# A change to a kernel

A Trainium2 kernel in Tile. Each change is traced through the code before it is run; then its result is given, and at the end why.

## The inputs

From the reference program:

~~~python
D_MODEL = 1024
BATCH = 1
SEQ = 512
DEPTH = 1
D_MIX = D_MODEL
W_CONF = D_MIX // 4
W_POOL = D_MIX // 4
W_SCONV = D_MIX // 4
W_ATTN = D_MIX - W_CONF - W_POOL - W_SCONV
CONF_WIDTH = 31
POOL_WINDOWS = (2, 4, 8, 16)
POOL_GROUP = W_POOL // len(POOL_WINDOWS)
SCONV_WIDTH = 3
ATTN_HEAD_DIM = 64
ATTN_HEADS = W_ATTN // ATTN_HEAD_DIM
ATTN_BLOCK = 128
SPLIT_SIZES = (W_CONF, W_CONF, W_POOL, W_SCONV, W_SCONV, W_SCONV, W_ATTN, W_ATTN, W_ATTN)
D_IN = sum(SPLIT_SIZES)
PEER_HEADS = 8
PEER_NKEYS = 128
PEER_EXPERTS = PEER_NKEYS * PEER_NKEYS
PEER_DKEY = 256
PEER_TOPK = 16
PEER_CHUNK = 128
DEEPNORM_ALPHA = (2 * DEPTH) ** 0.25
DEEPNORM_BETA = (8 * DEPTH) ** -0.25
LN_EPS = 1e-5
kernel_name = "hybrid_headgroup_peer_deepnorm"
_first_inputs = setup_inputs
_narrow_inputs = setup_inputs
~~~

The reference program's inputs, by name, type and shape:

~~~text
x: float32 [1, 512, 1024]
w_in: float32 [1, 1024, 2304]
conv_a_w: float32 [1, 31, 256]
conv_a_b: float32 [1, 256]
norm_a_g: float32 [1, 256]
norm_a_b: float32 [1, 256]
pool_w: float32 [1, 4, 64, 64]
pool_scale: float32 [1, 256]
conv_c_w: float32 [1, 3, 256]
w_out: float32 [1, 1024, 1024]
ln1_g: float32 [1, 1024]
ln1_b: float32 [1, 1024]
peer_wq: float32 [1, 1024, 2048]
peer_keys: float32 [1, 8, 2, 128, 128]
peer_u: float32 [1, 16384, 1024]
peer_v: float32 [1, 16384, 1024]
ln2_g: float32 [1, 1024]
ln2_b: float32 [1, 1024]
~~~

## The kernel

This version passes the check below. Parts that the changes do not touch are left out, as marked.

~~~python
from collections import deque
from contextlib import ExitStack
import numpy as np
import concourse.bass as bass
import concourse.tile as tile
from concourse import mybir
from concourse._compat import with_exitstack
F32 = mybir.dt.float32
FR = mybir.dt.float32r
F16 = mybir.dt.float16
BF = mybir.dt.bfloat16
I32 = mybir.dt.int32
U32 = mybir.dt.uint32
AF = mybir.ActivationFunctionType
OP = mybir.AluOpType
AX = mybir.AxisListType
PSUM = bass.MemoryType.PSUM
# ... lines 18 to 20 left out
T = 512
D = 1024
NI = 128
NB = T // 128
NH = 8
TOPK = 16
WINDOWS = (2, 4, 8, 16)
ROWLEN = [TOPK // (a + 1) for a in range(TOPK)]
START = np.concatenate([[0], np.cumsum(ROWLEN)[:-1]]).astype(np.float32)
NCAND = int(sum(ROWLEN))
ROWGROUPS = []
for _a in range(TOPK):
    if ROWGROUPS and ROWGROUPS[-1][2] == ROWLEN[_a]:
        ROWGROUPS[-1][1] += 1
    else:
        ROWGROUPS.append([_a, 1, ROWLEN[_a]])
SPT = 128
ND = T - SPT
HALF = SPT % 128 == 64
GSCALE = 4096.0
SG = 32
TG = 512 // SG
NG = ND // TG
# ... lines 44 to 50 stand in the diff
    ident = np.eye(128, dtype=np.float32)
    ntri = -(p[:, None] >= p[None, :]).astype(np.float32)
    mneg = (p[:, None] >= p[None, :]).astype(np.float32) * np.float32(NEG)
    nones = -np.ones((128, 128), np.float32)
    mean = np.full((128, 128), 1.0 / 256, np.float32)
    icnt = np.zeros((128, 2, 16), np.float32)
# ... lines 57 to 67 left out
    where, o = {}, 0
    for k, a in parts.items():
        where[k] = (o, a.shape[1])
        o += a.shape[1]
    return np.ascontiguousarray(np.concatenate(list(parts.values()), axis=1)), where
CST, WHERE = constants()
NCS = WHERE["start"][0]
@with_exitstack
def hybrid_kernel(ctx, tc, cst, xT, x, w_in, conv_a, vec_a, pool_w, conv_c, w_out, ln,
                  wq, keysT, uT, u, v, out, dbg=None):
    nc = tc.nc
    dbg = dbg or {}
    act, dve, pe, pool, sp = nc.scalar, nc.vector, nc.tensor, nc.gpsimd, nc.sync
    ctx.enter_context(tc.manual_schedule())
    const = ctx.enter_context(tc.tile_pool(name="const", bufs=1))
    wts = ctx.enter_context(tc.tile_pool(name="wts", bufs=1))
    xtp = ctx.enter_context(tc.tile_pool(name="xtp", bufs=1))
    psw = ctx.enter_context(tc.tile_pool(name="psw", bufs=2, space=PSUM))
# ... lines 86 to 104 stand in the diff
        pe.matmul(ps, lh, rh, start=start, stop=False)
        pe.matmul(ps, lh, rl, start=False, stop=False)
        pe.matmul(ps, ll, rh, start=False, stop=stop)
    def mm8(ps, w, xs, cols):
        for k in range(8):
            three_pass(ps, (w[0][:, k, :], w[1][:, k, :]), (xs[0][:, k, cols], xs[1][:, k, cols]), k == 0, k == 7)
# ... lines 111 to 113 left out
    one = const.tile([128, 1], F32, name="one")
# ... lines 115 to 117 left out
    i1T = const.tile([128, ND], F16, name="i1T")
    i2T = const.tile([128, ND], F16, name="i2T")
    gTh = const.tile([128, ND], F16, name="gTh")
    gTl = const.tile([128, ND], F16, name="gTl")
    idx0 = const.tile([128, 128], I32, name="idx0")
    gs0 = const.tile([128, 128], F32, name="gs0")
    x1T = (xtp.tile([128, 8, T], FR, name="x1Th"), xtp.tile([128, 8, T], FR, name="x1Tl"))
# ... lines 125 to 128 left out
        gs1 = const.tile([128, 64], F32, name="gs1")
    qctx = ctx.enter_context(ExitStack())
    qsp = qctx.enter_context(tc.tile_pool(name="qsp", bufs=2, side="right"))
    with ExitStack() as fctx:
        mx = fctx.enter_context(tc.tile_pool(name="mx", bufs=1))
        mixps = fctx.enter_context(ExitStack())
# ... lines 135 to 148 stand in the diff
        load_x(0)
        fetch(0)
        for k in range(1, 8):
            load_x(k)
        split(xr[:, 0, :], xh[:, 0, :], xl[:, 0, :])
# ... lines 154 to 176 stand in the diff
        ready(1)
        dve.memset(eps, EPS)
        dve.memset(one, 1.0)
        dve.tensor_copy(ident, cut("ident"))
        identb = mx.tile([128, 128], BF, name="identb")
        dve.tensor_copy(identb, cut("ident"))
        mneg = mx.tile([128, 128], BF, name="mneg")
# ... lines 184 to 187 left out
        dve.tensor_copy(dstart, cut("dstart"))
        ntri, nones, meanm = cut("ntri"), cut("nones"), cut("mean")
        icnt = cut("icnt").rearrange("p (c t) -> p c t", c=2)
        fills = deque()
        def fill(n):
            for _ in range(n):
# ... lines 194 to 218 stand in the diff
        OFF = [0, 512, 1024, 896]
        NK = [512, 384, 256, 128]
        att = {}
        def attn_z(h):
            c, hp = divmod(h, 2)
            rows = slice(64 * hp, 64 * hp + 64)
            z = fps.tile([128, 3 * 512], F32, name="z", bufs=1)
            for b in range(NB):
                zb = z[:, OFF[b]:OFF[b] + NK[b]]
                pe.matmul(zb, kT[rows, c, 128 * b:128 * b + 128], qT[rows, c, 128 * b:T],
                          start=b < 3, stop=False, skip_group_check=True)
                pe.matmul(zb[:, :128], identb, mneg, start=False, stop=True, skip_group_check=True)
            za = z[:, :1280]
            ab = mx.tile([128, 1280], F32, name="ab", bufs=1)
# ... lines 233 to 243 stand in the diff
                for j in range(b + 1, NB):
                    pe.matmul(zb[:, 128 * (j - b):], nones, s[:, OFF[j]:OFF[j] + NK[j]],
                              start=False, stop=j == NB - 1, skip_group_check=True)
            w = mx.tile([128, 1280], F32, name="ab", bufs=1)
            act.activation(w, z[:, :1280], AF.Exp)
            att[h] = w
        def attn_o(h):
            c, hp = divmod(h, 2)
# ... lines 252 to 258 stand in the diff
                    o = OFF[j] + 128 * (b - j)
                    pe.matmul(av[rows, 128 * b:128 * b + 128], vt[:, j, 64 * h:64 * h + 64], w[:, o:o + 128],
                              start=j == 0, stop=j == b)
            if hp == 1:
                copy_act(qT[:, c, :], av)
        ua = mx.tile([128, 2, 30 + T], F32, name="ua")
# ... lines 265 to 276 stand in the diff
                if j == 0:
                    dve.tensor_scalar(a, src, w, va[:, 0, c:c + 1], op0=OP.mult, op1=OP.add)
                elif j == 1:
                    dve.tensor_scalar(a, src, w, None, op0=OP.mult)
                else:
                    dve.scalar_tensor_tensor(a, src, w, a, op0=OP.mult, op1=OP.add)
            for j in range(31):
                fills.append(lambda j=j: tap(j))
            fills.append(lambda: dve.tensor_tensor(out=hA[:, c, :], in0=hA[:, c, :], in1=hB[:, c, :], op=OP.add))
# ... lines 286 to 312 stand in the diff
                fills.append(lambda: dve.tensor_tensor(out=dst[r, d:], in0=src[r, d:], in1=src[r, :L - d], op=OP.add))
            def finish(r, s, w):
                t16 = mx.tile([128, 16], F32, name="t16", bufs=2)
                fills.append(lambda: dve.scalar_tensor_tensor(pooled[r, c, 16:], s[r, 32:], 1.0 / w, p[r, 32:],
                                                              op0=OP.mult, op1=OP.subtract))
                fills.append(lambda: dve.tensor_tensor(out=t16[r], in0=s[r, 16:32], in1=icnt[r, c, :], op=OP.mult))
                fills.append(lambda: sub(pooled[r, c, :16], t16[r], p[r, 16:32]))
            every = slice(0, 128)
            a, b = sums
            dbl(a, p, 1, every)
            if c == 0:
                dbl(b, a, 2, up)
            else:
                dbl(b, a, 2, every)
                dbl(a, b, 4, every)
                dbl(b, a, 8, up)
            finish(dn, a, WINDOWS[2 * c])
            finish(up, b, WINDOWS[2 * c + 1])
        def pool_mix(c):
            pm = fps.tile([128, T], F32, name="b", bufs=3)
# ... lines 333 to 387 stand in the diff
        sq = [mx.tile([128, T], F32, name="sg", bufs=2) for c in range(2)]
# ... lines 389 to 401 stand in the diff
        ys = [hA[:, 0, :], hA[:, 1, :], pooled[:, 0, :], pooled[:, 1, :], ut[:, 0, 2:], ut[:, 1, 2:], qT[:, 0, :], qT[:, 1, :]]
        if "y" in dbg:
            for k in range(8):
                sp.dma_start(dbg["y"][:, k], ys[k])
        mixps.close()
        fps = fctx.enter_context(tc.tile_pool(name="fps", bufs=1, space=PSUM))
        lr = mx.tile([128, 4, D], F32, name="bigh")
        xb = mx.tile([128, 4, D], F32, name="bigl")
        for b in range(NB):
            sp.dma_start(xb[:, b, :], x[128 * b:128 * b + 128, :])
            if b == 0:
                sp.dma_start(lr[:, 0:2, :], ln[0:2].rearrange("a (o d) -> o a d", o=1).to_broadcast([128, 2, D]))
        hps = [0, 1]
        hraw = {h: load_raw(wq[h]) for h in (0, 1, 2)}
        hw = {}
        korder = (6, 7, 4, 2, 3, 5, 0, 1)
        def mix_out(b):
            s = slice(128 * b, 128 * b + 128)
            r = lr[:, 2 + b % 2, :]
            st = mx.tile([128, 2, 6], F32, name="st", bufs=2)
            for hf in range(2):
                cc = slice(512 * hf, 512 * hf + 512)
                ps = fps.tile([128, 512], F32, name="b", bufs=6)
                for i, k in enumerate(korder):
                    pe.matmul(ps, ys[k][:, s], wo[:, k, cc], start=i == 0, stop=i == 7)
                dve.scalar_tensor_tensor(r[:, cc], xb[:, b, cc], ALPHA, ps, op0=OP.mult, op1=OP.add)
                dve.bn_stats(st[:, hf, :], r[:, cc])
            mv = mx.tile([128, 2], F32, name="mv", bufs=2)
            dve.bn_aggr(mv, st.rearrange("p a b -> p (a b)"))
            sd = mx.tile([128, 1], F32, name="sd", bufs=2)
            act.activation(sd, mv[:, 1:2], AF.Sqrt, bias=eps)
            dve.scalar_tensor_tensor(r, r, mv[:, 0:1], lr[:, 0, :], op0=OP.subtract, op1=OP.mult)
# ... lines 434 to 441 left out
        def turn_x(b, x1):
            for q in range(2):
                ps = fps.tile([128, 4, 128], F32, name="b", bufs=6)
# ... lines 445 to 447 left out
                hi = x1T[0][:, 4 * q:4 * q + 4, 128 * b:128 * b + 128]
                copy_act(hi, ps)
                sub(x1T[1][:, 4 * q:4 * q + 4, 128 * b:128 * b + 128], ps, hi.bitcast(F32))
        hq = {}
        def q_half(h, hf):
            if hf == 0:
                hq[h] = fps.tile([128, T], F32, name="b", bufs=6)
            cc = slice(256 * hf, 256 * hf + 256)
            mm8(hq[h][:, cc], hw[h], x1T, cc)
# ... lines 457 to 462 left out
        for h in hps:
            hw[h] = split_w(hraw[h])
# ... lines 465 to 471 left out
        qTs = []
        for h in hps:
            q = qsp.tile([128, T], F32, name="qs", bufs=2)
            copy_act(q, hq[h])
            qTs.append(q)
    mp = ctx.enter_context(tc.tile_pool(name="mp", bufs=1))
    ring = mp.tile([128, RB, ND], F32, name="ring")
    usplit, uraw, gl = {}, {}, {}
    ucount = [0, 0]
    def u_load(b):
# ... lines 482 to 490 stand in the diff
        mm8(ps, usplit.pop(b), x1T, slice(SPT, T))
        if b < RAMP:
            gl[b] = ring[:, SG + b, :]
        else:
            gl[b] = mp.tile([128, ND], F32, name="gl", bufs=2)
        act.activation(gl[b], ps, AF.Gelu_apprx_tanh)
    with ExitStack() as rctx:
        fps = rctx.enter_context(tc.tile_pool(name="rps", bufs=1, space=PSUM))
        rt = rctx.enter_context(tc.tile_pool(name="rt", bufs=1, side="right"))
        keys = rt.tile([128, 16, 128], F32, name="keys")
        sp.dma_start(keys, keysT)
        bsA = rt.tile([128, NB, NH, TOPK], F32, name="bsA")
        i1A = rt.tile([128, NB, NH, TOPK], F32, name="i1A")
        i2A = rt.tile([128, NB, NH, TOPK], F32, name="i2A")
        pkz = [rt.tile([128, NB, TOPK + 1], F32, name=f"pkz{i}") for i in range(2)]
        i2z = [rt.tile([128, NB, TOPK + 1], F32, name=f"i2z{i}") for i in range(2)]
        for t in pkz + i2z:
            pool.memset(t[:, :, 0:1], 0.0)
        tops = {}
        def scores(hp, q):
            ps = fps.tile([128, NB, 128], F32, name="b", bufs=6)
            for b in range(NB):
                pe.matmul(ps[:, b, :], q[:, 128 * b:128 * b + 128], keys[:, hp, :], start=True, stop=True)
            sc = rt.tile([128, NB, 128], F32, name="sc", bufs=2)
            copy_act(sc, ps)
            if "sc" in dbg:
                sp.dma_start(dbg["sc"][:, hp], sc)
            return sc
        def top16(val, idx, src):
            for r8 in range(2):
                s8 = slice(8 * r8, 8 * r8 + 8)
# ... lines 522 to 528 left out
        def route_a(hp, sc):
            h, half = divmod(hp, 2)
            if half == 0:
                tops[h] = (rt.tile([128, 2, NB, TOPK], F32, name="s_top", bufs=2),
                           rt.tile([128, 2, NB, TOPK], U32, name="i_top", bufs=2))
# ... lines 534 to 542 stand in the diff
            cand = rt.tile([128, NB, NCAND], F32, name="cand", bufs=2)
            for a, n, m in ROWGROUPS:
                s0 = int(START[a])
                pool.tensor_tensor(
                    out=cand[:, :, s0:s0 + n * m].rearrange("p t (a b) -> p t a b", a=n),
                    in0=s_top[:, 0, :, a:a + n][:, :, :, None].to_broadcast([128, NB, n, m]),
                    in1=s_top[:, 1, :, None, :m].to_broadcast([128, NB, n, m]), op=OP.add)
            for i, z in enumerate((pkz[h % 2], i2z[h % 2])):
                pool.tensor_tensor(out=dl[:, i], in0=z[:, :, 1:], in1=z[:, :, :TOPK], op=OP.subtract)
            pool.tensor_tensor(out=dl[:, 0], in0=dl[:, 0], in1=dstart[:, None, :].to_broadcast([128, NB, TOPK]), op=OP.add)
            return dl, cand
        def lookup(val, table, delta):
            ge = rt.tile([128, NB, TOPK, TOPK], F16, name="ge", bufs=2)
            dve.tensor_tensor(out=ge, in0=val[:, :, None, :].to_broadcast([128, NB, TOPK, TOPK]),
                              in1=table[:, None].to_broadcast([128, NB, TOPK, TOPK]), op=OP.is_ge)
            pr = rt.tile([128, NB, TOPK, TOPK], F32, name="pr", bufs=2)
            pool.tensor_tensor(out=pr, in0=ge, in1=delta[:, :, :, None].to_broadcast([128, NB, TOPK, TOPK]), op=OP.mult)
            return pr.rearrange("p t a s -> p t s a")
        def add_up(dst, pr):
            with nc.allow_low_precision(reason="whole numbers below 2**14"):
                dve.tensor_reduce(out=dst, in_=pr, axis=AX.X, op=OP.add)
        def route_c(h, dl, cand):
# ... lines 565 to 571 stand in the diff
            add_up(pki, pr)
            sti = rt.tile([128, NB, TOPK], I32, name="sti", bufs=2)
            dve.tensor_scalar(sti, pki, 63, None, op0=OP.bitwise_and)
            i1i = rt.tile([128, NB, TOPK], I32, name="i1i", bufs=2)
# ... lines 576 to 590 stand in the diff
                nh[0] += 1
        def wq_load(hp):
            if hp < 16:
# ... lines 594 to 641 stand in the diff
        act.activation(gm, gm, AF.Exp)
        sm = rt.tile([128, NB * NH], F32, name="sm")
# ... lines 644 to 649 stand in the diff
        if "g" in dbg:
            sp.dma_start(dbg["g"], gA)
            sp.dma_start(dbg["i1"], i1v)
            sp.dma_start(dbg["i2"], i2v)
        b0 = SPT // 128
        for src, kind in ((i1v, 0), (i2v, 1), (gA, 2)):
            ps = fps.tile([128, T], F32, name="b", bufs=6)
            for b in range(b0, NB):
                pe.transpose(ps[:, 128 * b:128 * b + 128], src[:, b, :], ident)
            if kind < 2:
                copy_act((i1T, i2T)[kind], ps[:, SPT:])
            else:
                gf = rt.tile([128, ND], F32, name="gf")
                copy_act(gf, ps[:, SPT:], scale=GSCALE)
                copy_act(gTh, gf)
                sub(gTl, gf, gTh)
        dve.scalar_tensor_tensor(idx0, i1v[:, 0, :], 128.0, i2v[:, 0, :], op0=OP.mult, op1=OP.add)
        dve.tensor_copy(gs0, gA[:, 0, :])
        if HALF:
            ix = rt.tile([128, 128], I32, name="ix")
            dve.scalar_tensor_tensor(ix, i1v[:, 1, :], 128.0, i2v[:, 1, :], op0=OP.mult, op1=OP.add)
            for hf in range(2):
                sp.dma_start(idx1[64 * hf:64 * hf + 64, :], ix[:64, 64 * hf:64 * hf + 64])
                sp.dma_start(gs1[64 * hf:64 * hf + 64, :], gA[:64, 1, 64 * hf:64 * hf + 64])
    qctx.close()
    if "noexp" in dbg:
        return
    pacc = ctx.enter_context(tc.tile_pool(name="pacc", bufs=1, space=PSUM))
    mp2 = ctx.enter_context(tc.tile_pool(name="mp2", bufs=1))
    tiles = []
    t0 = SPT
    while t0 < T:
        n = min(128, T - t0)
        tiles.append((t0, n, [pacc.tile([128, 512], F32, name=f"acc{t0}_{hf}") for hf in range(2)]))
        t0 += n
    def g_hot(q, tg):
        s = slice(tg * TG, tg * TG + TG)
        n4 = TG // 4
        def four(t):
            return t[:, s].rearrange("p (g f) -> p g f", f=4)[:, :, None, :]
        B = mp2.tile([128, n4, 128, 4], F16, name="ohB", bufs=2)
        A = mp2.tile([128, n4, SG, 4], F16, name="ohA", bufs=2)
        Ah = mp2.tile([128, n4, SG, 4], F16, name="ohAh", bufs=2)
        Al = mp2.tile([128, n4, SG, 4], F16, name="ohAl", bufs=2)
        def one():
            dve.tensor_tensor(out=A, in0=four(i1T).to_broadcast([128, n4, SG, 4]),
                              in1=iota[:, None, SG * q:SG * q + SG, :].to_broadcast([128, n4, SG, 4]), op=OP.is_equal)
            dve.tensor_tensor(out=B, in0=four(i2T).to_broadcast([128, n4, 128, 4]),
                              in1=iota[:, None].to_broadcast([128, n4, 128, 4]), op=OP.is_equal)
        def two():
            dve.tensor_tensor(out=Ah, in0=A, in1=four(gTh).to_broadcast([128, n4, SG, 4]), op=OP.mult)
            dve.tensor_tensor(out=Al, in0=A, in1=four(gTl).to_broadcast([128, n4, SG, 4]), op=OP.mult)
        return one, two, (q, tg, B, Ah, Al)
    def g_mm(q, tg, B, Ah, Al):
        ps = psw.tile([128, TG, SG], F32, name="w")
        for t in range(TG):
            g, f = divmod(t, 4)
            pe.matmul(ps[:, t, :], B[:, g, :, f], Ah[:, g, :, f], start=True, stop=False)
            pe.matmul(ps[:, t, :], B[:, g, :, f], Al[:, g, :, f], start=False, stop=True)
        i = 0
        while i < SG:
            s = (SG * q + i) % RB
            n = min(SG - i, RB - s)
            copy_act(ring[:, s:s + n, tg * TG:tg * TG + TG].rearrange("p s t -> p t s"), ps[:, :, i:i + n],
                     scale=1.0 / GSCALE)
            i += n
    vraw, vsp, A2, af = {}, {}, {}, {}
    def v_load(b):
        if b < NI:
            vraw[b] = load_raw(v[128 * b:128 * b + 128, :].rearrange("p (a c) -> p a c", a=8))
    def v_split(b):
        if b < NI:
            vh = mp2.tile([128, D], FR, name="vh", bufs=2)
            vl = mp2.tile([128, D], FR, name="vl", bufs=2)
            split(vraw.pop(b).rearrange("p a c -> p (a c)"), vh, vl)
            vsp[b] = (vh, vl)
    def a_mul(b):
        if b < NI:
            af[b] = mp2.tile([128, ND], F32, name="af", bufs=2)
            dve.tensor_tensor(out=af[b], in0=gl.pop(b), in1=ring[:, b % RB, :], op=OP.mult)
            A2[b] = mp2.tile([128, 2 * ND], FR, name="A2", bufs=2)
            copy_act(A2[b][:, :ND], af[b])
    def a_low(b):
        if b < NI:
            a, f = A2[b], af.pop(b)
            if HALF:
                sub(a[:, ND:ND + 64], f[:, ND - 64:], a[:, ND - 64:ND].bitcast(F32))
            m = ND // 128 * 128
            sub(a[:, 2 * ND - m:], f[:, :m], a[:, :m].bitcast(F32))
    def v_block(b):
        (vh, vl), a = vsp.pop(b), A2.pop(b)
        for t0, n, acc in tiles:
# ... lines 742 to 775 left out
            t = wts.tile([128, 8, 128], F32, name="wraw", bufs=3).rearrange("p a c -> p (a c)")
# ... lines 777 to 782 left out
        for hf in range(2):
            cc = slice(512 * hf, 512 * hf + 512)
            dve.scalar_tensor_tensor(r[:n, cc], x1[:n, cc], ALPHA, f[hf], op0=OP.mult, op1=OP.add)
        for hf in range(2):
# ... lines 787 to 792 left out
    def finish_b(key):
        r, mv, sd, n = fin[key]
        dve.scalar_tensor_tensor(r[:n], r[:n], mv[:n, 0:1], lnp[0][:n], op0=OP.subtract, op1=OP.mult)
        dve.reciprocal(sd[:n], sd[:n])
    def finish_c(key):
        r, mv, sd, n = fin.pop(key)
        for hf in range(2):
            cc = slice(512 * hf, 512 * hf + 512)
            dve.scalar_tensor_tensor(r[:n, cc], r[:n, cc], sd[:n], lnp[1][:n, cc], op0=OP.mult, op1=OP.add)
            sp.dma_start(out[key:key + n, cc], r[:n, cc])
    facc = mp2.tile([128, D], F32, name="facc")
    sparse, gq = deque(), deque()
    units = [(0, idx0, gs0, x1s, 128)]
    W = 32
    for i, idx, gs, xs, n in units:
        for g in range(n // W + 1):
            for j in range(W):
                if g * W < n:
                    gq.append(("u", i, idx, W * g + j))
                    sparse.append((1, lambda i=i, idx=idx, xs=xs, j=W * g + j: sparse_u(i, idx, xs, j)))
                if g > 0:
                    gq.append(("v", i, idx, W * (g - 1) + j))
                    sparse.append((1, lambda i=i, idx=idx, j=W * (g - 1) + j: sparse_v(i, idx, facc, j)))
            if g * W < n:
                sparse.append((0, lambda gs=gs, g=g: sparse_act(gs, W * g, W)))
        nsp = len(sparse)
    def pull():
        if gq:
            kind, i, idx, j = gq.popleft()
            gats[(kind, i, j)] = gather(u if kind == "u" else v, idx, j)
    def work(n):
        for _ in range(n):
            if sparse:
                used, f = sparse.popleft()
                f()
                if used:
                    pull()
    for _ in range(3):
# ... lines 831 to 842 stand in the diff
    a_low(0)
    plan = {}
    for q in range(1, NQ):
        base = SG * (q - 1) + LEAD
        for tg in range(NG):
            plan.setdefault(base + tg * (SG - LEAD) // NG, []).append((q, tg))
    groups = deque(g for b in sorted(plan) for g in plan[b])
    hot = deque()
    def prep():
        if groups:
            one, two, mm = g_hot(*groups.popleft())
            one()
            two()
            hot.append(mm)
    for b in range(NI):
        run_h = b + 1 >= RAMP and b + 1 < NI
        todo = len(plan.get(b, []))
        if b + 1 >= RAMP - 1:
            u_split(b + 2)
            u_load(b + 4)
        v_split(b + 1)
        v_load(b + 2)
# ... lines 865 to 870 left out
        for i in range(todo):
            g_mm(*hot.popleft())
# ... lines 873 to 882 left out
        if b == NI - 3:
            xres = {}
            for t0, n, acc in tiles:
                xres[t0] = (mp2.tile([128, D], F32, name="gat", bufs=4) if t0 == tiles[0][0] else
                            wts.tile([128, 8, 128], F32, name="whi" if n == 128 else "wlo", bufs=2).rearrange("p a c -> p (a c)"))
# ... lines 888 to 894 left out
    for i, (t0, n, acc) in enumerate(tiles):
# ... lines 896 to 920 left out
def kernel(**inputs):
# ... lines 922 to 925 left out
    args = [nc.dram_tensor(f"in_{n}", a.shape, mybir.dt.from_np(a.dtype), kind="ExternalInput").ap()
            for n, a in arrays.items()]
    args.append(nc.dram_tensor("out_0", (T, D), F32, kind="ExternalOutput").ap())
# ... lines 929 to 932 left out
~~~

## The check

Each version is built for the chip and then run in the instruction-level simulator with its race detector on. The run must end, and the outputs must be finite and agree with the reference within bounds. A version can fail by a data race, a semaphore race, a deadlock, NaN or inf, wrong values, a read of memory that it has not written, or a refusal by the build. The simulator fills memory that was never written with NaN and refuses most reads of bytes that still belong to an earlier tile. Tile gives a tile its slot at its first write; tiles of one tag take their slots in the order in which the code first writes them, while other ready work may be reordered; a deadlock over slots is found when the kernel is built.

## Change 1, to the kernel above

~~~diff
--- before.py
+++ after.py
@@ -44,7 +44,8 @@
 NQ = NI // SG
 RB = 48
 RAMP = RB - SG
-QRAMP = 10
+RSTEPS = (4, 8, 12, 16, 17)
+NRT = 9
 LEAD = 2 * SG - RB
 def constants():
     p = np.arange(128)
@@ -86,19 +87,19 @@
     dram = ctx.enter_context(tc.tile_pool(name="dram", bufs=1, space=bass.MemoryType.DRAM))
     def copy_act(o, i, scale=1.0):
         return act.activation(o, i, AF.Copy, scale=scale)
-    def sub(o, a, b):
-        dve.tensor_tensor(out=o, in0=a, in1=b, op=OP.subtract)
-    def split(raw, hi, lo):
+    def sub(o, a, b, eng=dve):
+        eng.tensor_tensor(out=o, in0=a, in1=b, op=OP.subtract)
+    def split(raw, hi, lo, eng=dve):
         copy_act(hi, raw)
-        sub(lo, raw, hi.bitcast(F32))
+        sub(lo, raw, hi.bitcast(F32), eng)
     def load_raw(src):
         raw = wts.tile([128, 8, 128], F32, name="wraw", bufs=3)
         sp.dma_start(raw, src)
         return raw
-    def split_w(raw):
-        hi = wts.tile([128, 8, 128], FR, name="whi", bufs=2)
-        lo = wts.tile([128, 8, 128], FR, name="wlo", bufs=2)
-        split(raw, hi, lo)
+    def split_w(raw, eng=dve, where=wts):
+        hi = where.tile([128, 8, 128], FR, name="whi", bufs=2)
+        lo = where.tile([128, 8, 128], FR, name="wlo", bufs=2)
+        split(raw, hi, lo, eng)
         return hi, lo
     def three_pass(ps, lhs, rhs, start, stop):
         (lh, ll), (rh, rl) = lhs, rhs
@@ -135,14 +136,14 @@
         fps = mixps.enter_context(tc.tile_pool(name="mps", bufs=1, space=PSUM))
         xh = mx.tile([128, 8, T], FR, name="bigh")
         xl = mx.tile([128, 8, T], FR, name="bigl")
-        order = [12, 14, 16, 17, 13, 15, 2, 0, 3, 1, 4, 5, 10, 6, 11, 7, 8, 9]
+        order = [2, 0, 12, 14, 16, 17, 3, 1, 13, 15, 4, 5, 10, 6, 11, 7, 8, 9]
         raws, splits = {}, {}
         def fetch(i):
             if i < len(order):
                 raws[i] = load_raw(w_in[order[i]])
         def ready(i):
             if i < len(order):
-                splits[i] = split_w(raws.pop(i))
+                splits[i] = split_w(raws.pop(i), pool if i else dve)
         xr = mx.tile([128, 8, T], F32, name="wo")
         def load_x(k):
             sp.dma_start(xr[:, k, :], xT[:, k, :])
@@ -154,23 +155,23 @@
         ready(0)
         fetch(1)
         cs = mx.tile([128, NCS], F32, name="cs")
-        act.dma_start(cs, cst[:, :NCS])
+        pool.dma_start(cs, cst[:, :NCS])
         cs2 = mx.tile([128, CST.shape[1] - NCS], F32, name="ab", bufs=1)
-        act.dma_start(cs2, cst[:, NCS:])
+        pool.dma_start(cs2, cst[:, NCS:])
         def cut(name):
             o, n = WHERE[name]
             return cs[:, o:o + n] if o < NCS else cs2[:, o - NCS:o - NCS + n]
         cva = mx.tile([128, 2, 31], F32, name="cva")
-        act.dma_start(cva, conv_a)
+        pool.dma_start(cva, conv_a)
         va = mx.tile([128, 4, 2], F32, name="va")
-        act.dma_start(va, vec_a)
+        pool.dma_start(va, vec_a)
         cvc = mx.tile([128, 2, 3], F32, name="cvc")
-        act.dma_start(cvc, conv_c)
+        pool.dma_start(cvc, conv_c)
         pw = mx.tile([128, 2, 128], F32, name="pw")
         pool.memset(pw, 0.0)
         for g in range(4):
             h = 64 * (g % 2)
-            act.dma_start(pw[h:h + 64, g // 2, h:h + 64], pool_w[g])
+            pool.dma_start(pw[h:h + 64, g // 2, h:h + 64], pool_w[g])
         for k in range(1, 8):
             split(xr[:, k, :], xh[:, k, :], xl[:, k, :])
         fetch(2)
@@ -194,25 +195,27 @@
                 if fills:
                     fills.popleft()()
         step = [0]
-        def project():
+        def project(n, consume):
             i = step[0]
             step[0] += 1
             ps = fps.tile([128, T], F32, name="b", bufs=3)
             mm8(ps, splits.pop(i), (xh, xl), slice(0, T))
             fetch(i + 3)
+            fill(n)
+            r = consume(ps)
             ready(i + 2)
-            return ps
+            return r
         qT = mx.tile([128, 2, T], F32, name="qT")
         kT = mx.tile([128, 2, T], F32, name="kT")
         vt = mx.tile([128, NB, 256], F32, name="vt")
-        def put(dst, c, scale=1.0):
-            copy_act(dst[:, c, :], project(), scale=scale)
-        def put_v(c):
+        def put(n, dst, c, scale=1.0):
+            project(n, lambda ps: copy_act(dst[:, c, :], ps, scale=scale))
+        def put_v(n, c):
             vT = mx.tile([128, T], F32, name="sg", bufs=2)
-            copy_act(vT, project())
+            project(n, lambda ps: copy_act(vT, ps))
             return vT
         def turn_v(c, vT):
-            ps = fps.tile([128, NB, 128], F32, name="b", bufs=3)
+            ps = psw.tile([128, NB, 128], F32, name="w")
             for b in range(NB):
                 pe.transpose(ps[:, b, :], vT[:, 128 * b:128 * b + 128], ident)
             copy_act(vt[:, :, 128 * c:128 * c + 128], ps)
@@ -233,11 +236,11 @@
             act.activation(ab, za, AF.Abs)
             act.activation(ab, ab, AF.Exp, scale=-1.0)
             act.activation(ab, ab, AF.Ln, bias=one)
+            att[h] = (z, ab)
+        def attn_s(h):
+            z, ab = att[h]
             s = mx.tile([128, 1280], F32, name="sp", bufs=1)
-            dve.scalar_tensor_tensor(s, za, 0.0, ab, op0=OP.max, op1=OP.add)
-            att[h] = (z, s)
-        def attn_s(h):
-            z, s = att[h]
+            dve.scalar_tensor_tensor(s, z[:, :1280], 0.0, ab, op0=OP.max, op1=OP.add)
             for b in range(NB):
                 zb = z[:, OFF[b]:OFF[b] + NK[b]]
                 pe.matmul(zb, ntri, s[:, OFF[b]:OFF[b] + NK[b]], start=False, stop=b == NB - 1, skip_group_check=True)
@@ -252,7 +255,7 @@
             rows = slice(64 * hp, 64 * hp + 64)
             w = att.pop(h)
             if hp == 0:
-                att["av"] = fps.tile([128, T], F32, name="b", bufs=3)
+                att["av"] = psw.tile([128, T], F32, name="w")
             av = att["av"]
             for b in range(NB):
                 for j in range(b + 1):
@@ -265,12 +268,14 @@
         dve.memset(ua[:, :, :30], 0.0)
         hA = mx.tile([128, 2, T], F32, name="hA")
         hB = mx.tile([128, 2, T], F32, name="hB")
-        def gate(c):
+        def gate(n, c):
             sg = mx.tile([128, T], F32, name="sg", bufs=2)
-            act.activation(sg, project(), AF.Sigmoid)
+            project(n, lambda ps: act.activation(sg, ps, AF.Sigmoid))
             return sg
-        def value(c, sg):
-            dve.tensor_tensor(out=ua[:, c, 30:], in0=project(), in1=sg, op=OP.mult)
+        def times(dst, b):
+            return lambda ps: dve.tensor_tensor(out=dst, in0=ps, in1=b, op=OP.mult)
+        def value(n, c, sg):
+            project(n, times(ua[:, c, 30:], sg))
             def tap(j):
                 a = (hA, hB)[j % 2][:, c, :]
                 src, w = ua[:, c, j:j + T], cva[:, c, j:j + 1]
@@ -286,27 +291,24 @@
         ut = mx.tile([128, 2, 2 + T], F32, name="ut")
         dve.memset(ut[:, :, :2], 0.0)
         h3 = {}
-        def short_gate(c):
-            g = mx.tile([128, T], F32, name="sg", bufs=2)
-            copy_act(g, project())
-            return g
-        def short_value(c, g):
-            dve.tensor_tensor(out=ut[:, c, 2:], in0=project(), in1=g, op=OP.mult)
+        short_gate = put_v
+        def short_value(n, c, g):
+            project(n, times(ut[:, c, 2:], g))
             h = mx.tile([128, T], F32, name="h3", bufs=2)
             fills.append(lambda: dve.tensor_scalar(h, ut[:, c, 0:T], cvc[:, c, 0:1], None, op0=OP.mult))
             for j in range(1, 3):
                 fills.append(lambda j=j: dve.scalar_tensor_tensor(h, ut[:, c, j:j + T], cvc[:, c, j:j + 1], h,
                                                                   op0=OP.mult, op1=OP.add))
             h3[c] = h
-        def short_out(c):
-            dve.tensor_tensor(out=ut[:, c, 2:], in0=project(), in1=h3[c], op=OP.mult)
+        def short_out(n, c):
+            project(n, times(ut[:, c, 2:], h3[c]))
         L = 16 + T
         up, dn = slice(64, 128), slice(0, 64)
         pooled = mx.tile([128, 2, T], F32, name="pooled")
-        def pool_in(c):
+        def pool_in(n, c):
             p = mx.tile([128, L], F32, name="pp", bufs=2)
-            dve.memset(p[:, :16], 0.0)
-            copy_act(p[:, 16:], project())
+            pool.memset(p[:, :16], 0.0)
+            project(n, lambda ps: copy_act(p[:, 16:], ps))
             sums = [mx.tile([128, L], F32, name=f"s{i}", bufs=1) for i in range(2)]
             def dbl(dst, src, d, r):
                 fills.append(lambda: dve.tensor_copy(dst[r, :d], src[r, :d]))
@@ -333,55 +335,38 @@
             pe.matmul(pm, pw[:, c, :], pooled[:, c, :], start=True, stop=True)
             act.activation(pooled[:, c, :], pm, AF.Copy, scale=va[:, 3, c:c + 1])
         wo = mx.tile([128, 8, D], F32, name="wo")
-        put(qT, 0, 0.125)
-        put(kT, 0)
-        v0 = put_v(0)
-        v1 = put_v(1)
+        value(0, 0, gate(0, 0))
+        put(6, qT, 0, 0.125)
+        put(6, kT, 0)
         attn_z(0)
+        v0 = put_v(5, 0)
+        v1 = put_v(5, 1)
         turn_v(0, v0)
-        put(qT, 1, 0.125)
         attn_s(0)
-        turn_v(1, v1)
-        put(kT, 1)
+        g1 = gate(8, 1)
+        for k in range(8):
+            sp.dma_start(wo[:, k, :], w_out[128 * k:128 * k + 128, :])
         attn_o(0)
         attn_z(1)
-        for k in range(8):
-            sp.dma_start(wo[:, k, :], w_out[128 * k:128 * k + 128, :])
-        g0 = gate(0)
+        value(2, 1, g1)
+        put(8, qT, 1, 0.125)
         attn_s(1)
-        value(0, g0)
-        fill(4)
+        put(7, kT, 1)
         attn_o(1)
+        turn_v(1, v1)
         attn_z(2)
-        fill(4)
-        g1 = gate(1)
-        fill(4)
+        pool_in(5, 0)
+        pool_in(5, 1)
         attn_s(2)
-        fill(6)
-        value(1, g1)
-        fill(6)
+        s0 = short_gate(8, 0)
         attn_o(2)
         attn_z(3)
-        fill(6)
-        pool_in(0)
-        fill(4)
+        short_value(5, 0, s0)
+        s1 = short_gate(7, 1)
         attn_s(3)
-        fill(8)
-        pool_in(1)
-        fill(6)
+        short_value(7, 1, s1)
         attn_o(3)
-        fill(4)
-        s0 = short_gate(0)
-        fill(5)
-        short_value(0, s0)
-        fill(5)
-        s1 = short_gate(1)
-        fill(6)
-        short_value(1, s1)
         fill(100)
-        pool_mix(0)
-        short_out(0)
-        pool_mix(1)
         pm = fps.tile([128, T], F32, name="b", bufs=3)
         for c in range(2):
             pe.matmul(pm, meanm, hA[:, c, :], start=c == 0, stop=c == 1)
@@ -389,13 +374,16 @@
         for c in range(2):
             sub(hA[:, c, :], hA[:, c, :], pm)
             act.activation(sq[c], hA[:, c, :], AF.Square)
-        short_out(1)
+        short_out(0, 0)
+        pool_mix(0)
+        pool_mix(1)
         pv = fps.tile([128, T], F32, name="b", bufs=3)
         for c in range(2):
             pe.matmul(pv, meanm, sq[c], start=c == 0, stop=c == 1)
         rs = mx.tile([128, T], F32, name="h3", bufs=2)
         act.activation(rs, pv, AF.Sqrt, bias=eps)
         dve.reciprocal(rs, rs)
+        short_out(0, 1)
         for c in range(2):
             dve.tensor_tensor(out=hA[:, c, :], in0=hA[:, c, :], in1=rs, op=OP.mult)
             act.activation(hA[:, c, :], hA[:, c, :], AF.Silu, bias=va[:, 2, c:c + 1], scale=va[:, 1, c:c + 1])
@@ -482,9 +470,9 @@
         while ucount[0] <= min(b, NI - 1):
             uraw[ucount[0]] = load_raw(uT[ucount[0]])
             ucount[0] += 1
-    def u_split(b):
+    def u_split(b, eng=dve):
         while ucount[1] <= min(b, NI - 1):
-            usplit[ucount[1]] = split_w(uraw.pop(ucount[1]))
+            usplit[ucount[1]] = split_w(uraw.pop(ucount[1]), eng)
             ucount[1] += 1
     def h_block(b):
         ps = psw.tile([128, 512], F32, name="w")[:, :ND]
@@ -534,9 +522,9 @@
             s_top, i_top = tops[h]
             top16(s_top[:, half], i_top[:, half], sc)
             if half == 0:
-                copy_act(pkz[h % 2][:, :, 1:], i_top[:, 0], scale=64.0)
+                pool.tensor_scalar(pkz[h % 2][:, :, 1:], i_top[:, 0], 64.0, None, op0=OP.mult)
             else:
-                copy_act(i2z[h % 2][:, :, 1:], i_top[:, 1])
+                pool.tensor_copy(i2z[h % 2][:, :, 1:], i_top[:, 1])
         def route_b(h):
             s_top, i_top = tops.pop(h)
             dl = rt.tile([128, 2, NB, TOPK], F32, name="dl", bufs=2)
@@ -565,7 +553,7 @@
             pos = rt.tile([128, NB, TOPK], U32, name="pos", bufs=2)
             top16(bsA[:, :, h, :], pos, cand)
             pf = rt.tile([128, NB, TOPK], F16, name="pf", bufs=2)
-            copy_act(pf, pos)
+            dve.tensor_copy(pf, pos)
             return dl, pf, lookup(pf, startc, dl[:, 0])
         def route_d(h, dl, pf, pr):
             pki = rt.tile([128, NB, TOPK], I32, name="pki", bufs=2)
@@ -576,15 +564,17 @@
             dve.tensor_scalar(i1i, pki, 6, None, op0=OP.logical_shift_right)
             bf = rt.tile([128, NB, TOPK], F16, name="bf", bufs=2)
             sub(bf, pf, sti)
-            copy_act(i1A[:, :, h, :], i1i)
+            pool.tensor_copy(i1A[:, :, h, :], i1i)
             return lookup(bf, rankc, dl[:, 1])
         def route_e(h, pr):
             add_up(i2A[:, :, h, :], pr)
         nh = [0]
         dense = "noexp" not in dbg
         def ramp_split():
-            if dense and nh[0] < RAMP:
-                u_split(nh[0])
+            if dense and ucount[1] < RAMP:
+                u_load(ucount[1])
+                u_split(ucount[1], pool)
+                u_load(ucount[1])
         def ramp_block():
             if dense and nh[0] < RAMP:
                 h_block(nh[0])
@@ -594,48 +584,50 @@
                 hraw[hp] = load_raw(wq[hp])
         def wq_split(hp):
             if hp < 16:
-                hw[hp] = split_w(hraw.pop(hp))
-        sc, state = {}, {}
-        sc[0] = scores(0, qTs[0])
+                hw[hp] = split_w(hraw.pop(hp), pool, rt)
+        def q_proj(hp):
+            ps = fps.tile([128, T], F32, name="b", bufs=6)
+            mm8(ps, hw.pop(hp), x1T, slice(0, T))
+            q = qsp.tile([128, T], F32, name="qs", bufs=2)
+            copy_act(q, ps)
+            return q
+        sc, state, qs = {}, {}, {0: qTs[0], 1: qTs[1]}
         wq_split(2)
-        if dense:
-            u_load(0)
         wq_load(3)
-        sc[1] = scores(1, qTs[1])
-        route_a(0, sc.pop(0))
-        ramp_split()
+        wq_load(4)
+        sc[0] = scores(0, qs.pop(0))
         for hp in range(2, 18):
-            h, odd = divmod(hp, 2)
+            odd = hp % 2
+            wq_split(hp + 1)
+            wq_load(hp + 3)
+            if hp in RSTEPS:
+                ramp_split()
             if hp < 16:
-                ps = fps.tile([128, T], F32, name="b", bufs=6)
-                mm8(ps, hw.pop(hp), x1T, slice(0, T))
-                q = qsp.tile([128, T], F32, name="qs", bufs=2)
-                copy_act(q, ps)
-            if hp - 1 < 16:
-                route_a(hp - 1, sc.pop(hp - 1))
-            wq_split(hp + 1)
-            if dense:
-                u_load(nh[0] + 1)
-            wq_load(hp + 2)
+                qs[hp] = q_proj(hp)
+            route_a(hp - 2, sc.pop(hp - 2))
+            if hp < 17:
+                sc[hp - 1] = scores(hp - 1, qs.pop(hp - 1))
             if odd:
-                if h - 3 >= 0:
-                    route_e(h - 3, state.pop(h - 3))
+                if hp >= 5:
+                    h = (hp - 5) // 2
+                    state[h] = route_d(h, *state[h])
+                h = (hp - 3) // 2
+                state[h] = route_b(h)
             else:
-                if h - 2 >= 0:
-                    state[h - 2] = route_d(h - 2, *state[h - 2])
-            ramp_block()
-            if odd:
-                state[h - 1] = route_c(h - 1, *state[h - 1])
-            else:
-                state[h - 1] = route_b(h - 1)
+                if hp >= 6:
+                    h = (hp - 6) // 2
+                    route_e(h, state.pop(h))
+                if hp >= 4:
+                    h = (hp - 4) // 2
+                    state[h] = route_c(h, *state[h])
+            if hp in RSTEPS:
+                ramp_block()
+        for _ in range(2):
             ramp_split()
-            if hp < 16:
-                sc[hp] = scores(hp, q)
-        state[7] = route_d(7, *state[7])
+        state[7] = route_c(7, *state[7])
         route_e(6, state.pop(6))
         ramp_block()
         ramp_split()
-        route_e(7, state.pop(7))
         gm = rt.tile([128, NB * NH, TOPK], F32, name="gm")
         bsv = bsA.rearrange("p t h k -> p (t h) k")
         sub(gm, bsv, bsv[:, :, 0:1].to_broadcast([128, NB * NH, TOPK]))
@@ -644,6 +636,11 @@
         dve.tensor_reduce(out=sm, in_=gm, axis=AX.X, op=OP.add)
         dve.reciprocal(sm, sm)
         dve.tensor_tensor(out=gm, in0=gm, in1=sm[:, :, None].to_broadcast([128, NB * NH, TOPK]), op=OP.mult)
+        state[7] = route_d(7, *state[7])
+        route_e(7, state.pop(7))
+        while ucount[1] < NRT:
+            ramp_block()
+            ramp_split()
         gA = gm.rearrange("p (t h) k -> p t (h k)", t=NB)
         i1v = i1A.rearrange("p t h k -> p t (h k)")
         i2v = i2A.rearrange("p t h k -> p t (h k)")
@@ -831,12 +828,22 @@
         pull()
     v_load(0)
     v_load(1)
+    ramp_split()
+    ready = g_hot(0, 0)
+    ready[0]()
+    ready[1]()
     for tg in range(NG):
-        one, two, mm = g_hot(0, tg)
-        one()
-        two()
+        cur = ready
+        if tg + 1 < NG:
+            ready = g_hot(0, tg + 1)
+            ready[0]()
+            ready[1]()
+        if tg % 2 == 0 or tg + 2 * (RAMP - nh[0]) > NG:
+            ramp_block()
+            ramp_split()
+        g_mm(*cur[2])
+    while nh[0] < RAMP:
         ramp_block()
-        g_mm(*mm)
         ramp_split()
     v_split(0)
     a_mul(0)
~~~

### Trace

1. The diff in order.
- Constants: `QRAMP` goes; `RSTEPS = (4, 8, 12, 16, 17)` and `NRT = 9` come. RAMP = RB - SG = 16.
- `sub`, `split`, `split_w` gain an engine; `split_w` gains a pool. Default tags `whi`, `wlo` in `wts`, bufs=2.
- Projection order, `ready` on pool, constant DMAs moved from act to pool.
- `project(n, consume)`; `turn_v` and `av` move to psw `w` (2 banks); attn softplus moves to `attn_s`.
- Mixer schedule and tail reordered; tags `sg`, `h3`, `ab`, `b`.
- Router: `u_split` gains an engine, conversions go to pool/dve, `wq_split` writes `rt` tiles, the loop is re-pipelined, `ramp_split` counts by `ucount[1]`.
- Router tail: route_d(7) and route_e(7) later, a `while ucount[1] < NRT` loop.
- Dense start: one `ramp_split()`, `g_hot` one group ahead, blocks on even tg.

2. Does the projection order match its consumers? order[0], order[1] = 2, 0 go to `gate(0, 0)` and `value(0, 0, ...)`; then q0, k0, v0, v1 take 12, 14, 16, 17; gate and value of c=1 take 3, 1; q1, k1 take 13, 15; pool 4, 5; then 10, 6, 11, 7, 8, 9. Eighteen calls, eighteen entries. `whi` holds i and i+1; `ready(i + 2)` follows `mm8(ps, splits.pop(i), ...)`, so its slot is freed by earlier matmuls.

3. Mixer tags. `sg`: v0 and v1 are live, `turn_v(0, v0)` comes before g1, g1 is used by `value(2, 1, g1)`, and v1 ends at `turn_v(1, v1)` before s0. Never three. `h3`: rs is the third tile and is written before `short_out(0, 1)` reads h3[1], but `short_out(0, 0)` has already released h3[0]; two suffice. `ab`: `attn_s` reads it into `s` before the `w` tile of the same tag is written. PSUM: z 3 banks, b 3, w 2, total 8. `av` spans attn_o(0) to attn_o(1), with no `turn_v` between; even one would fit.

4. Do the filters finish? Two taps sets give 64 lambdas, pools 10 + 14, short convs 6, total 94; `fill(100)` empties what is left in FIFO order before `pm`, `short_out` and `pool_mix`.

5. New pool operands: `pool.tensor_scalar(pkz..., i_top[:, 0], 64.0, ...)`, the tensor_copies and the splits read and write SBUF only. PSUM reads stay on act and dve, so the skill page on PSUM, which bars GpSimd from it, is respected. The pool DMAs do not cast.

6. Router loop by hand. Before it: split 2, loads 3 and 4, scores 0. hp=2: split 3, load 5, q2, route_a(0), scores 1. hp=3: split 4 takes the slot freed by q2's matmuls; route_a(1), then route_b(0) with both halves present. hp=4: route_c(0); hp=5: route_d(0), route_b(1); hp=6: route_e(0), route_c(1). hp=17: route_a(15), route_d(6), route_b(7). After it c7, e6, d7, e7: `pr` holds d6's and c7's, two, as bufs=2. `qs` and `sc` likewise never exceed two.

7. `wraw`, bufs=3. At hp=4: split 5, load 7, so 6 and 7 are held; ramp_split loads u0, splits it, loads u1: 6, 7, u1. hp=5 frees 6 before load 8. Three throughout, given that a slot comes from the free ones.

8. Does `usplit` ever exceed its two slots? Count splits (`ucount[1]`) against blocks (`nh[0]`); each ramp_split splits exactly one since `u_split(ucount[1])` stops after it.
- hp = 4, 8, 12, 16, 17: one split, one block each. ucount[1] = 5, nh = 5, outstanding 0.
- `for _ in range(2): ramp_split()`: u5, u6. ucount[1] = 7, outstanding 2.
- `ramp_block()` takes u5, nh = 6; `ramp_split()` makes u7, ucount[1] = 8. Outstanding u6, u7.
- `while ucount[1] < NRT`: 8 < 9, block u6, nh = 7; split u8, ucount[1] = 9. Loop ends. Outstanding u7, u8.
- After `v_load(1)`: `ramp_split()` splits u9. 9 < 16, so the guard lets it through. A third `whi` and `wlo` tile is first written while u7 and u8 hold both slots.

9. What releases u7? Its last readers are the matmuls of h_block(7), issued by `ramp_block()` at tg=0, later in the code. So `copy_act(hi, raw)` for u9 on act waits on PE work written after it. Might that work still run? PE's h_block(7) needs a psw `w` slot; the latest `w` tiles printed are blocks 5 and 6, whose Gelus stand earlier on act. So u9 alone could be overtaken by PE.

10. Follow the next trip. NG = 384 / 16 = 24. tg=0: block 7 (nh = 8), gelu 7, ramp_split for u10, then `g_mm(*cur[2])`. u10 needs u8's slot, released by block 8. Block 8 comes at tg=2, since at tg=1 the test 1 + 2·8 = 17 > 24 is false.
The `w` tiles in order: block 7, g_mm(0), g_mm(1), block 8, over two slots. Block 8 needs g_mm(0)'s slot, freed by `copy_act(ring[...], ps...)` of g_mm(0) on act. On act that copy stands behind the u10 copy.
Chain: u10 copy waits for block 8's matmuls; block 8 waits for g_mm(0)'s copy; g_mm(0)'s copy is behind the u10 copy. The skill page on the PSUM buffer states that ScalarE's queue is strict FIFO, so with act in code order the cycle closes.

11. Could reordering open it? The kernel enters `tc.manual_schedule()`, which points to the order as written. Moving g_mm(0)'s ring copy ahead of the u10 copy on act would break the cycle. What the builder does under that setting is not printed, so this is the remaining doubt. The left-out lines of the dense start precede these blocks and cannot consume u7, as `usplit.pop(b)` is reached only through h_block.

12. Other places. `g_hot` one ahead uses two slots of `ohB`, `ohA`, `ohAh`, `ohAl`: tg+1 is built before g_mm(tg), and tg+2 after it, so bufs=2 fits. The name `ready` is rebound only after the last `project`. `rt` gains 16 KiB of `whi`/`wlo` per partition; the total cannot be formed from the printed lines.

13. Weighing: numbers and operands hold in the mixer and router. The one fault found is the slot excess in the ramp: three split pairs of u for two buffers, with the third's release behind work that the act queue blocks. The forecast is a deadlock over slots, reported at the build; the residual risk to that is a scheduler that reorders act.

Verdict before the run: it deadlocks (chance of passing: 22 in 100).

### Result

The version deadlocked.

~~~text
DeadlockException: Deadlock detected!
Tile w_3165 (needed by I-3166, InstMatmult from kernel.py::106) is waiting for a slot of tag 'w' (without tag= or offset=, a tile's tag is its name) of pool 'psw' (bufs=2); all of that tag's slots are held by w_3081, w_3123.
Tile wraw_3079 (needed by I-3080, InstDMACopy from kernel.py::97) is waiting for a slot of tag 'wraw' (without tag= or offset=, a tile's tag is its name) of pool 'wts' (bufs=3); all of that tag's slots are held by wraw_3023, wraw_3025, wraw_3031.
Tile ohB_3231 (needed by I-3236, InstTensorTensor from kernel.py::694) is waiting for a slot of tag 'ohB' (without tag= or offset=, a tile's tag is its name) of pool 'mp2' (bufs=2); all of that tag's slots are held by ohB_3115, ohB_3157.
Tile whi_3075 (needed by I-3077, InstActivation from kernel.py::89) is waiting for a slot of tag 'whi' (without tag= or offset=, a tile's tag is its name) of pool 'wts' (bufs=2); all of that tag's slots are held by whi_2967, whi_3027.
If the tiles on a line above must be live at the same time, raise bufs= for their tag or give some of them another tag.
  line 936, in kernel: with tile.TileContext(nc) as tc:
~~~

## Why change 1 failed

Another version passed the same check. Against the failing version (the hunks that bear on the fault; 7 others are left out):

~~~diff
--- before.py
+++ after.py
@@ -671,15 +677,8 @@
     qctx.close()
     if "noexp" in dbg:
         return
-    pacc = ctx.enter_context(tc.tile_pool(name="pacc", bufs=1, space=PSUM))
     mp2 = ctx.enter_context(tc.tile_pool(name="mp2", bufs=1))
-    tiles = []
-    t0 = SPT
-    while t0 < T:
-        n = min(128, T - t0)
-        tiles.append((t0, n, [pacc.tile([128, 512], F32, name=f"acc{t0}_{hf}") for hf in range(2)]))
-        t0 += n
-    def g_hot(q, tg):
+    def g_hot(q, tg, eng=dve):
         s = slice(tg * TG, tg * TG + TG)
         n4 = TG // 4
         def four(t):
@@ -695,10 +694,11 @@
                               in1=iota[:, None].to_broadcast([128, n4, 128, 4]), op=OP.is_equal)
         def two():
             dve.tensor_tensor(out=Ah, in0=A, in1=four(gTh).to_broadcast([128, n4, SG, 4]), op=OP.mult)
-            dve.tensor_tensor(out=Al, in0=A, in1=four(gTl).to_broadcast([128, n4, SG, 4]), op=OP.mult)
+            eng.tensor_tensor(out=Al, in0=A, in1=four(gTl).to_broadcast([128, n4, SG, 4]), op=OP.mult)
         return one, two, (q, tg, B, Ah, Al)
-    def g_mm(q, tg, B, Ah, Al):
-        ps = psw.tile([128, TG, SG], F32, name="w")
+    def g_mm(q, tg, B, Ah, Al, ps=None):
+        if ps is None:
+            ps = psw.tile([128, TG, SG], F32, name="w")
         for t in range(TG):
             g, f = divmod(t, 4)
             pe.matmul(ps[:, t, :], B[:, g, :, f], Ah[:, g, :, f], start=True, stop=False)
@@ -826,25 +826,34 @@
                     pull()
     for _ in range(3):
         pull()
-    v_load(0)
-    v_load(1)
-    ramp_split()
-    ready = g_hot(0, 0)
-    ready[0]()
-    ready[1]()
-    for tg in range(NG):
-        cur = ready
-        if tg + 1 < NG:
-            ready = g_hot(0, tg + 1)
-            ready[0]()
-            ready[1]()
-        if tg % 2 == 0 or tg + 2 * (RAMP - nh[0]) > NG:
+    with tc.tile_pool(name="gps", bufs=4, space=PSUM) as gps:
+        ahead = deque()
+        NGH = RAMP - nh[0]
+        for tg in range(NG + 1):
+            if tg < NG:
+                one, two, mm = g_hot(0, tg, pool)
+                one()
+                two()
+                ahead.append(mm)
+            if tg == 0:
+                continue
+            if (tg - 1) * NGH // NG != tg * NGH // NG:
+                ramp_block()
+                ramp_split()
+            if tg == NG - 4:
+                v_load(0)
+                v_load(1)
+            g_mm(*ahead.popleft(), gps.tile([128, TG, SG], F32, name="g"))
+        while nh[0] < RAMP:
             ramp_block()
             ramp_split()
-        g_mm(*cur[2])
-    while nh[0] < RAMP:
-        ramp_block()
-        ramp_split()
+    pacc = ctx.enter_context(tc.tile_pool(name="pacc", bufs=1, space=PSUM))
+    tiles = []
+    t0 = SPT
+    while t0 < T:
+        n = min(128, T - t0)
+        tiles.append((t0, n, [pacc.tile([128, 512], F32, name=f"acc{t0}_{hf}") for hf in range(2)]))
+        t0 += n
     v_split(0)
     a_mul(0)
     a_low(0)
~~~

The slot rule comes from the check's text and the code: a tile gets its slot at first write, and `whi` in `wts` and `w` in `psw` have two slots each. After the router, nine u blocks are split and seven multiplied. The added `ramp_split()` after `v_load(1)` splits u9, so each later split of the ramp needs the slot of a block not yet written.

At tg=0, block 7 runs and `ramp_split()` splits u10: likely `whi_3075`, needed by the activation I-3077. `whi_2967` (u8) and `whi_3027` (u9) hold the slots. u8 is freed only by `h_block(8)`, at tg=2, likely `w_3165`. The two `w` slots are held by `w_3081` and `w_3123`, likely `g_mm` of groups 0 and 1, whose copies to `ring` are on act behind I-3077. That closes the cycle. The `wraw` and `ohB` lines follow from it.

The earlier kernel split only `u_split(nh[0])`, the next block. The repair drops the extra `ramp_split()`, so block 7 comes before the split of u9, and it gives `g_mm` its own PSUM pool `gps`, with `pacc` opened later. By the count each cut alone breaks the cycle (each alone not run). Both remove the wait rather than hide it.

On a chip. The build stops while the instructions are being ordered, so no program exists and nothing reaches a chip.

The trace in hindsight. The forecast was right, and by the right cause. Step 10 decided it: u10's copy waits for block 8, block 8 for the copy of `g_mm(0)`, and that copy stands behind u10's on act. The message shows the same tags and holders. Step 9 was right that u9 alone gets through: `whi_3027` holds a slot.

Recounted: nine splits against seven blocks, 17 > 24 false at tg=1, 94 fills, eight PSUM banks.

Step 11 left open whether the builder would move the ring copies ahead on act; the result settles that it did not. Step 12 could not form the space total.

To carry over. When a change prepares operands further ahead of their consumer, count the live tiles at each new split. If a split needs a slot that only a later block frees, check whether that block needs another tag whose release stands behind the split on the same in-order engine.
